# A change to a kernel

A Trainium2 kernel in raw Bass. Each change is traced through the code before it is run; then its result is given, and at the end why.

## The inputs

From the reference program:

~~~python
D_MODEL = 1024
BATCH = 1
SEQ = 1024
DEPTH = 1
ATTN_HEADS = 8
ATTN_HEAD_DIM = 64
ATTN_V_DIM = 2 * ATTN_HEAD_DIM
ROPE_THETA = 500000.0
ROPE_DIM = ATTN_HEAD_DIM // 4
Q_BLOCK = 128
GMLP_WIDTH = D_MODEL
GMLP_GROUPS = 8
GMLP_GROUP_DIM = GMLP_WIDTH // GMLP_GROUPS
GMLP_CHUNK = 128
PEER_HEADS = 8
PEER_KEYS = 128
PEER_EXPERTS = PEER_KEYS * PEER_KEYS
PEER_TOPK = 16
PEER_QDIM = 256
PEER_HALF = PEER_QDIM // 2
PEER_TOKEN_BLOCK = 128
NORM_EPS = 1e-6
N_MOD = 6
Q_COLS = ATTN_HEADS * 2 * ATTN_HEAD_DIM
K_COLS = ATTN_HEADS * 2 * ATTN_HEAD_DIM
V_COLS = ATTN_HEADS * ATTN_V_DIM
Z_COLS = 2 * GMLP_WIDTH
GATE_COLS = 2 * D_MODEL
IN_COLS = Q_COLS + K_COLS + V_COLS + Z_COLS + GATE_COLS
SPLITS = [Q_COLS, Q_COLS + K_COLS, Q_COLS + K_COLS + V_COLS, Q_COLS + K_COLS + V_COLS + Z_COLS]
kernel_name = "hybrid_diffattn_gmlp_peer_encoder"
~~~

The reference program's inputs, by name, type and shape:

~~~text
x: float32 [1, 1024, 1024]
c: float32 [1, 1024]
positions: int32 [1, 1024]
w_ada: float32 [1, 1024, 6144]
b_ada: float32 [1, 6144]
g_pre_mix: float32 [1, 1024]
g_post_mix: float32 [1, 1024]
w_in: float32 [1, 1024, 7168]
lambda_q1: float32 [1, 64]
lambda_k1: float32 [1, 64]
lambda_q2: float32 [1, 64]
lambda_k2: float32 [1, 64]
g_subln: float32 [1, 128]
w_attn_branch: float32 [1, 1024, 1024]
gmlp_ln_g: float32 [1, 1024]
gmlp_ln_b: float32 [1, 1024]
w_spatial: float32 [1, 8, 128, 128]
b_spatial: float32 [1, 8, 128]
w_gmlp_branch: float32 [1, 1024, 1024]
w_out: float32 [1, 1024, 1024]
g_pre_ffn: float32 [1, 1024]
g_post_ffn: float32 [1, 1024]
w_peer_q: float32 [1, 1024, 2048]
peer_sub_keys: float32 [1, 8, 2, 128, 128]
peer_u: float32 [1, 16384, 1024]
peer_v: float32 [1, 16384, 1024]
~~~

## The kernel

This version passes the check below. Parts that the changes do not touch are left out, as marked.

~~~python
import math
from contextlib import ExitStack
import numpy as np
import concourse.bass as bass
from concourse import mybir
F32 = mybir.dt.float32
F32R = mybir.dt.float32r
F16 = mybir.dt.float16
I32 = mybir.dt.int32
U32 = mybir.dt.uint32
ALU = mybir.AluOpType
ACT = mybir.ActivationFunctionType
AXX = mybir.AxisListType.X
P = 128
T = 1024
D = 1024
KT = D // P
TB = T // P
HALF = 512
HEADS = 8
MAP_DIM = 64
TOPK = 16
SIDES = 2 * HEADS
KEYS = 128
NMOD = 6 * KT
EPS = 1e-6
LAMBDA_INIT = 0.8 - 0.6 * math.exp(-0.3 * 0)
SCALE = MAP_DIM ** -0.5
ROPE_DIM = MAP_DIM // 4
ROPE_THETA = 500000.0
LOWEST = -3.0e38
# ... lines 32 to 38 stand in the diff
        self.nc, self.a = nc, a
        self.ctx = ExitStack()
        self.stage_sems = []
    def sb(self, ctx, name, shape, dt=F32):
        return ctx.enter_context(self.nc.sbuf_tensor(name, shape, dt))
    def sem(self, name):
        self.stage_sems.append(self.nc.alloc_semaphore(name=name))
        return self.stage_sems[-1]
    def stage_end(self):
        self.nc.all_engine_barrier()
        self.nc.clear_and_free_semaphores(self.stage_sems)
        self.nc.all_engine_barrier()
        self.stage_sems = []
    def scratch(self, name, shape):
        return self.nc.dram_tensor(name, shape, F32, kind="Internal").ap()
    def build(self):
        nc = self.nc
        with self.ctx:
            c = self.ctx
            self.ident = self.sb(c, "ident", [P, P])
# ... lines 59 to 63 left out
            self.coef = self.sb(c, "coef", [P, 4 * KT])
            self.lam = self.sb(c, "lam", [P, 1])
            self.psum = c.enter_context(nc.psum_tensor("psum", [P, 8, HALF], F32))
            self.gate_scr = self.scratch("gate_scratch", [2 * KT, P, T])
            self.u_scr = self.scratch("gelu_u_scratch", [KT, P, T])
# ... lines 69 to 78 stand in the diff
                hi = self.sb(acts, "in_hi", [P, KT, T], F32R)
                lo = self.sb(acts, "in_lo", [P, KT, T], F32R)
                with ExitStack() as rope_scope:
                    self.cos = self.sb(rope_scope, "cos", [P, T])
                    self.sin = self.sb(rope_scope, "sin", [P, T])
                    self.rotate = self.sb(rope_scope, "rotate", [P, P])
                    with ExitStack() as s:
                        x = self.sb(s, "x", [P, KT, T])
                        self.conditioning(x)
                        self.rms_modulate("pre_mix", x, self.coef[:, 0:KT], self.mod[:, 0:KT], hi, lo)
                        self.stage_end()
                    self.attention(hi, lo)
                    self.stage_end()
                self.gmlp_and_gates(hi, lo)
                self.stage_end()
                with ExitStack() as mixing:
                    wide = self.sb(mixing, "mixed", [P, KT, T])
                    self.branches(wide, hi, lo)
                    self.stage_end()
                    total = self.sb(mixing, "out_total", [P, T])
                    self.out_projection(wide, hi, lo, total)
                    self.stage_end()
                    x1 = self.sb(mixing, "x1", [P, KT, T])
                    self.add_normed("mix", wide, self.coef[:, KT:2 * KT], self.a["xT"].rearrange("(k p) t -> p k t", p=P), x1,
                                    self.x1_scr.rearrange("k p t -> p k t"), total=total, squares_too=True)
                    self.rms_modulate("pre_ffn", x1, self.coef[:, 2 * KT:3 * KT], self.mod[:, 3 * KT:4 * KT], hi, lo, summed_before=True)
                    self.stage_end()
                lists = [far.enter_context(nc.sbuf_tensor(name, [P, NG, P], dt, side="right"))
# ... lines 107 to 116 stand in the diff
        nc, a = self.nc, self.a
        NBUF = 4
        NOW = 2 * KT
        x_loaded = self.sem("x_loaded")
# ... lines 121 to 129 left out
        with ExitStack() as s:
            ada = self.sb(s, "ada", [P, NBUF, 2, D])
            cb = self.sb(s, "cb", [P, D])
            junk = self.sb(s, "junk", [P, 2, D])
# ... lines 134 to 141 left out
            with nc.Block() as block:
                @block.sync
                def _(sp):
                    sp.dma_start(cb[:], a["c"].to_broadcast([P, D])).then_inc(small, 16)
                    sp.dma_start(self.ident[:], a["ident"]).then_inc(small, 16)
# ... lines 147 to 169 left out
                def _(dve):
# ... lines 171 to 178 left out
                    for i in range(2):
                        dve.tensor_tensor_reduce(out=junk[:, i, 0:MAP_DIM], in0=lams[:, 2 * i], in1=lams[:, 2 * i + 1],
                                                 scale=1.0, scalar=0.0, op0=ALU.mult, op1=ALU.add,
# ... lines 182 to 217 left out
        for half in range(2):
            last = pe.matmul(to[half], self.ones_head[:], diag[:, half * HALF:(half + 1) * HALF], start=True, stop=True)
        return last
    def mean_square(self, name, src, rstd, sq, total=None, summed_before=False):
        nc, ps = self.nc, self.psum
# ... lines 223 to 229 left out
        spread = self.sem(f"{name}_spread")
# ... lines 231 to 278 left out
    def square_means(self, pe, bank, squares, ones, first=0):
# ... lines 280 to 285 left out
    def rms_modulate(self, name, x, gain, shift, hi, lo, summed_before=False):
# ... lines 287 to 291 left out
        with ExitStack() as s:
# ... lines 293 to 295 left out
            with nc.Block() as block:
                @block.vector
                def _(dve):
                    def scale(k):
# ... lines 300 to 315 left out
    def product3(self, pe, out, w_hi, w_lo, x_hi, x_lo, start, stop):
        pe.matmul(out, w_hi, x_hi, start=start, stop=False)
        pe.matmul(out, w_hi, x_lo, start=False, stop=False)
        return pe.matmul(out, w_lo, x_hi, start=False, stop=stop)
    def projection(self, name, wt, first, x_hi, x_lo, tiles, act_out=None, dve_out=None, pe_after=None, dve_after=None, pool_program=None,
# ... lines 321 to 330 left out
        with ExitStack() as c:
# ... lines 332 to 346 left out
            with nc.Block() as block:
# ... lines 348 to 367 left out
                def _(act):
                    def split(j, s):
                        act.wait_ge(loaded[s], j * 8 + (16 - 8 * s))
                        act.wait_ge(product, j + 1)
                        act.activation(flat(w_hi, s), raw[:, s], ACT.Copy).then_inc(w_hi_done, 1)
# ... lines 373 to 393 left out
                def _(dve):
                    dve.sem_inc(w_split, 2)
                    def split(j, s):
                        dve.wait_ge(w_hi_done, j + 1)
                        dve.tensor_tensor(flat(w_lo, s), raw[:, s], flat(w_hi, s).bitcast(F32), ALU.subtract).then_inc(w_split, 1)
# ... lines 399 to 473 left out
    def attention(self, h_hi, h_lo):
        nc, w = self.nc, self.a["w_in"]
        ps = self.psum
# ... lines 477 to 480 left out
        KK, QQ, VV = range(3)
# ... lines 482 to 497 left out
        mixed = self.sem("att_mixed")
        a_turned = self.sem("att_a_turned")
        a_hi_done = self.sem("att_a_hi")
        a_split = self.sem("att_a_split")
# ... lines 502 to 504 left out
        with ExitStack() as c:
# ... lines 506 to 546 left out
            SPLITS = {0: (QQ, 0), 2: (VV, 0), 4: (KK, 1)}
# ... lines 548 to 813 left out
        nc, a, ps = self.nc, self.a, self.psum
# ... lines 815 to 823 left out
        dotted = self.sem("gates_dotted")
# ... lines 825 to 916 left out
    def spatial(self, zv, rstd, w, bias, tables):
        nc, a, ps = self.nc, self.a, self.psum
# ... lines 919 to 926 left out
        v_hi_done = self.sem("spatial_v_hi")
        v_split = self.sem("spatial_v_split")
        mixed = self.sem("spatial_mixed")
        biased = self.sem("spatial_biased")
        gated = self.sem("spatial_gated")
        u_loaded = [self.sem(f"spatial_u_loaded{s}") for s in range(2)]
# ... lines 933 to 936 left out
        with ExitStack() as c:
# ... lines 938 to 944 left out
            with nc.Block() as block:
# ... lines 946 to 1014 left out
                def _(pe):
# ... lines 1016 to 1024 left out
                    def mix(j, s):
                        pe.wait_ge(v_split, j + 1)
                        pe.wait_ge(biased, j + 1)
                        for k in range(TB):
                            cols = slice(k * P, (k + 1) * P)
# ... lines 1030 to 1051 left out
    def head_norm(self, o, hi, lo):
        nc, ps = self.nc, self.psum
# ... lines 1054 to 1060 left out
        spread = self.sem("head_spread")
# ... lines 1062 to 1116 left out
    def load_gates(self, gate, first, g_loaded, also=lambda pool, it, s: None):
# ... lines 1118 to 1125 left out
    def attention_branch(self, wide, x_hi, x_lo, sg_hi, sg_lo):
        g_loaded = [self.sem(f"attn_gate_loaded{i}") for i in range(2)]
# ... lines 1128 to 1153 left out
    def spatial_branch(self, wide, x_hi, x_lo, m_hi, m_lo):
        g_loaded = [self.sem(f"spat_gate_loaded{i}") for i in range(2)]
# ... lines 1156 to 1193 left out
    def add_normed(self, name, y, coef, base_dram, x1, dst_dram, total=None, squares_too=False):
        nc, ps = self.nc, self.psum
# ... lines 1196 to 1201 left out
        with ExitStack() as c:
# ... lines 1203 to 1209 left out
            with nc.Block() as block:
# ... lines 1211 to 1217 left out
                def _(dve):
                    def scale(k):
# ... lines 1220 to 1255 left out
    def token_rows(self, h2_hi, h2_lo):
        nc, ps = self.nc, self.psum
# ... lines 1258 to 1260 left out
        with ExitStack() as c:
            rows = self.sb(c, "h2_rows", [P, 2, D])
            to = [ps[:, 2 * s:2 * s + 2].rearrange("p b t -> p (b t)") for s in range(2)]
            with nc.Block() as block:
                @block.tensor
                def _(pe):
                    for g in range(NG):
                        if g >= 2:
                            pe.wait_ge(copied, g - 1)
                        tok = slice((ND + g) * P, (ND + g + 1) * P)
# ... lines 1271 to 1276 left out
                def _(act):
                    for g in range(NG):
# ... lines 1279 to 1281 left out
                        act.activation(rows[:, g % 2], to[g % 2], ACT.Copy).then_inc(copied, 1)
                        act.wait_ge(copied, g + 1)
                        act.dma_start(self.h2_scr[g], rows[:, g % 2]).then_inc(stored[g % 2], 16)
                    for s in range(2):
                        act.wait_ge(stored[s], 16 * (NG // 2))
    def side_tops(self, h2_hi, h2_lo, vals, idxs):
        nc, a, ps = self.nc, self.a, self.psum
# ... lines 1289 to 1297 left out
        with ExitStack() as c:
# ... lines 1299 to 1301 left out
            with nc.Block() as block:
# ... lines 1303 to 1306 left out
                def _(act):
                    act.wait_ge(keys_loaded, 16)
                    act.activation(k_hi[:], k_raw[:], ACT.Copy).then_inc(keys_hi_done, 1)
                @block.vector
                def _(dve):
                    dve.wait_ge(keys_hi_done, 1)
                    dve.tensor_tensor(k_lo[:], k_raw[:], k_hi[:].bitcast(F32), ALU.subtract).then_inc(keys_split, 1)
# ... lines 1314 to 1319 left out
            def act_out(act, j, s, acc, emptied):
                act.wait_ge(scored, j + 1)
                act.activation(q_hi[:, s], acc, ACT.Copy).then_inc(q_hi_done, 1)
            def dve_out(dve, j, s, acc, emptied):
                dve.wait_ge(q_hi_done, j + 1)
                dve.tensor_tensor(q_lo[:, s], acc, q_hi[:, s].bitcast(F32), ALU.subtract).then_inc(emptied, 1)
            def top(dve, j, s):
# ... lines 1327 to 1351 left out
                assert n[0] == NTOPS
            def pe_after(pe, j, s, emptied):
# ... lines 1354 to 1357 left out
                for b in range(TB):
                    q = slice(b * P, (b + 1) * P)
# ... lines 1360 to 1368 left out
            self.projection("rq", a["w_peer"], 0, h2_hi, h2_lo, SIDES, act_out=act_out, dve_out=dve_out,
                            pe_after=pe_after, dve_after=top)
    def up_and_lists(self, vals, idxs, h2_hi, h2_lo, expert_at, expert_of, weight_of, dots):
        nc, a, ps = self.nc, self.a, self.psum
        SEL = HEADS * TOPK
        GROUP, QUAD = 8, 4
# ... lines 1375 to 1384 stand in the diff
        exp_out = self.sem("sc_exp_out")
        chosen = self.sem("sc_chosen")
        turned = self.sem("sc_turned")
        listed = self.sem("sc_listed")
# ... lines 1389 to 1395 left out
        u_loaded = [self.sem(f"sc_u_loaded{s}") for s in range(2)]
        u_hi_done = self.sem("sc_u_hi")
        u_split = self.sem("sc_u_split")
        hidden = self.sem("sc_hidden")
        gelu_done = self.sem("sc_gelu")
        h_stored = [self.sem(f"sc_h_stored{s}") for s in range(2)]
        hid = [ps[:, s] for s in range(2)]
        U_RING = 4
        TAIL = C - LATE
        PER_CHUNK = EARLY_DOTS // TAIL
        EXP_AT, CHOSEN_AT, TURN_AT, LIST_AT = 4, 9, 11, 14
        rows_loaded = [self.sem(f"sc_rows_loaded{s}") for s in range(2)]
        u_got = [self.sem(f"sc_u_got{r}") for r in range(U_RING)]
        dotted = self.sem("sc_dotted")
        SPLITS = 4
        u_hi = [h2_hi[:, 2 * r:2 * r + 2, HALF:T] for r in range(SPLITS)]
        u_lo = [h2_lo[:, 2 * r:2 * r + 2, HALF:T] for r in range(SPLITS)]
        with ExitStack() as c:
# ... lines 1414 to 1432 left out
            u_raw = self.sb(c, "sc_u_raw", [P, 2, D])
            gelu = self.sb(c, "sc_gelu_t", [P, 2, HALF])
            rows = [w[:].rearrange("k s g n -> k (s g n)").bitcast(F32) for w in (away, second)]
            flat_cand = (cand[:].rearrange("p h a b -> p (h a b)"), cand2[:].rearrange("p h c -> p (h c)"))
            u_rows = [flat_cand[r // 2][:, r % 2 * D:(r % 2 + 1) * D] for r in range(U_RING)]
            with nc.Block() as block:
                @block.sync
                def _(sp):
                    dst = self.route_scr.rearrange("i j (b t) -> b j i t", t=P)
                    def load(j):
                        if j >= C:
                            return
                        if j >= 2:
                            sp.wait_ge(u_split, j - 1)
                        sp.dma_start(u_raw[:, j % 2], a["peer_uT"][j]).then_inc(u_loaded[j % 2], 16)
# ... lines 1448 to 1453 left out
                    for b in range(ND + 1):
                        if b == ND:
                            sp.wait_ge(onehots, ND * GROUPS)
                            sp.dma_start(rows[0], self.h2_scr[0]).then_inc(rows_loaded[0], 16)
                        if b:
                            sp.wait_ge(staged, QUADS * b)
                        if b == ND:
                            sp.dma_start(rows[1], self.h2_scr[1]).then_inc(rows_loaded[1], 16)
# ... lines 1462 to 1469 left out
                    for s in range(2):
                        sp.wait_ge(h_stored[s], 16 * (C // 2))
                @block.gpsimd
                def _(pool):
                    pool.iota(iota16[:], [[1, TOPK]], base=0, channel_multiplier=0, allow_small_or_imprecise_dtypes=True).then_inc(iotas, 1)
                    pool.iota(key_of[:], [[1, KEYS]], base=0, channel_multiplier=0, allow_small_or_imprecise_dtypes=True).then_inc(iotas, 1)
                    every_u = self.u_rows.rearrange("i j d -> (i j) d")
                    def fetch_u(n):
                        r = n % U_RING
                        if n >= U_RING:
                            pool.wait_ge(dotted, n - U_RING + 1)
                        pool.indirect_dma_start(u_rows[r], None, every_u,
                                                bass.IndirectOffsetOnAxis(ap=expert_at[:, n // P, n % P:n % P + 1], axis=0)).then_inc(u_got[r], 16)
                    for j in range(C):
                        s, r = j % 2, j % SPLITS
                        pool.wait_ge(u_hi_done, j + 1)
                        pool.tensor_tensor(u_lo[r], u_raw[:, s].rearrange("p (h n) -> p h n", h=2), u_hi[r].bitcast(F32), ALU.subtract).then_inc(u_split, 1)
                        if j >= LATE + SPLITS - 1:
                            if j == LATE + SPLITS - 1:
                                pool.wait_ge(listed, NG)
# ... lines 1490 to 1494 left out
                def _(dve):
# ... lines 1496 to 1502 left out
                    def routing(n, part):
# ... lines 1504 to 1560 left out
                        elif part == 9:
# ... lines 1562 to 1566 left out
                            to = weight if g < 0 else weight_of[:, g].rearrange("p (h k) -> p h k", k=TOPK)
# ... lines 1568 to 1605 left out
                    def dot(n):
# ... lines 1607 to 1609 left out
                        dve.wait_ge(u_got[r], 16 * (n // U_RING + 1))
                        dve.tensor_tensor_reduce(out=u_rows[r], in0=u_rows[r], in1=rows[g], scale=1.0, scalar=0.0,
                                                 op0=ALU.mult, op1=ALU.add, accum_out=dots[:, g, n % P:n % P + 1]).then_inc(dotted, 1)
# ... lines 1613 to 1617 left out
                    dve.wait_ge(listed, NG)
                    for n in range(EARLY_DOTS):
                        dot(n)
                    dve.wait_ge(dotted, EARLY_DOTS)
                @block.scalar
                def _(act):
                    def split(j):
                        s = j % 2
                        act.wait_ge(u_loaded[s], 16 * (j // 2 + 1))
                        act.activation(u_hi[j % SPLITS], u_raw[:, s].rearrange("p (h n) -> p h n", h=2), ACT.Copy).then_inc(u_hi_done, 1)
                    def chunk(j):
                        s = j % 2
                        act.wait_ge(hidden, j + 1)
                        if j >= 2:
                            act.wait_ge(h_stored[s], 16 * (j // 2))
                        act.activation(gelu[:, s], hid[s], ACT.Gelu_apprx_tanh).then_inc(gelu_done, 1)
                        act.wait_ge(gelu_done, j + 1)
                        act.dma_start(self.h_scr[j], gelu[:, s]).then_inc(h_stored[s], 16)
# ... lines 1636 to 1651 left out
                    for b in range(ND):
# ... lines 1653 to 1664 left out
                        for q in range(GROUPS):
                            for quad in (2 * q, 2 * q + 1):
                                act.wait_ge(matrices, b * QUADS + quad + 1)
                                act.activation(stage[:, :, quad * QUAD:(quad + 1) * QUAD].rearrange("j i t -> j t i"),
                                               ps[:, 4 + quad % 4].rearrange("j (t i) -> j t i", i=KEYS), ACT.Copy).then_inc(staged, 1)
# ... lines 1670 to 1680 left out
                def _(pe):
                    def piece(j, k):
                        s, r = j % 2, j % SPLITS
                        if k == 0:
                            pe.wait_ge(u_split, j + 1)
                            if j >= 2:
                                pe.wait_ge(gelu_done, j - 1)
                        part, cols = k // 4, slice((k % 4) * P, (k % 4 + 1) * P)
                        last = self.product3(pe, hid[s], u_hi[r][:, part, cols], u_lo[r][:, part, cols], h2_hi[:, k, 0:HALF], h2_lo[:, k, 0:HALF],
                                             k == 0, k == KT - 1)
                        if k == KT - 1:
                            last.then_inc(hidden, 1)
                    for b in range(ND):
                        for i in range(AHEAD):
                            for k in range(KT):
                                piece(b * PER_BLOCK + i, k)
# ... lines 1697 to 1699 left out
                        for i in range(3):
                            last = pe.transpose(ps[:, 4, i * P:(i + 1) * P], picks[:, i], self.ident[:])
                        last.then_inc(turned, 1)
                        for q in range(GROUPS):
                            for unit in range(UNITS * q, UNITS * (q + 1)):
                                piece(b * PER_BLOCK + AHEAD + unit // KT, unit % KT)
                            pe.wait_ge(onehots, b * GROUPS + q + 1)
                            s = q % 2
                            for half in range(2):
# ... lines 1709 to 1713 left out
                                for t in range(QUAD):
                                    to = ps[:, 4 + quad % 4, t * KEYS:(t + 1) * KEYS]
                                    tok = half * QUAD + t
                                    pe.matmul(to, second[:, s, tok], w_hi[:, s, tok], start=True, stop=False)
                                    last = pe.matmul(to, second[:, s, tok], w_lo[:, s, tok], start=False, stop=True)
                                last.then_inc(matrices, 1)
                            if q == TURN_AT:
                                pe.wait_ge(chosen, 2 * b + 2)
                                if b >= 2:
                                    pe.wait_ge(listed, b - 1)
                                pe.transpose(ps[:, 2 + b % 2, 0:P], picks[:, 0], self.ident[:]).then_inc(turned, 1)
# ... lines 1725 to 1742 stand in the diff
        a_hi_done = self.sem("ex_a_hi")
        a_split = self.sem("ex_a_split")
        v_hi_done = self.sem("ex_v_hi")
        v_split = self.sem("ex_v_split")
        summed = self.sem("ex_summed")
        added = self.sem("ex_added")
        zeroed = self.sem("ex_zeroed")
        dotted = self.sem("ex_dotted")
# ... lines 1751 to 1796 stand in the diff
                    every_u = self.u_rows.rearrange("i j d -> (i j) d")
                    def fetch_u(n):
# ... lines 1799 to 1804 stand in the diff
                        r = m % V_RING
                        if m >= V_RING:
                            pool.wait_ge(mixed, m - V_RING + 1)
                        for lane in range(LANES):
# ... lines 1809 to 1866 stand in the diff
                            to = y[:, n, 0:HALF]
                            dve.wait_ge(summed, pair * KT + n + 1)
                            dve.tensor_tensor(to, to, ps[:, n % 4], ALU.add).then_inc(added, 1)
                    def gates(b):
                        dve.wait_ge(curved, b + 1)
                        dve.tensor_tensor(curve[:], curve[:], weight_of[:, b], ALU.mult).then_inc(gated, 1)
                    for j in range(C):
                        s, ring = j % 2, j % 4
                        if j % SEG == 0:
                            gates(j // SEG)
# ... lines 1877 to 1883 stand in the diff
                        if j == 2:
                            dve.wait_ge(zeroed, 2)
                        if j >= 2:
                            add(j // 2 - 1, tiles[0:1])
# ... lines 1888 to 1898 stand in the diff
                            add(j // 2 - 1, tiles[2:3])
                        for n in next_dots[2:3]:
                            dot(n)
                        if j >= 2:
                            add(j // 2 - 1, tiles[3:4])
                        for n in next_dots[3:4]:
                            dot(n)
                    add(C // 2 - 1, range(KT))
                @block.tensor
                def _(pe):
# ... lines 1909 to 1940 stand in the diff
                        for n in range(KT):
                            d = slice(n * P, (n + 1) * P)
                            if pair or n >= 4:
# ... lines 1944 to 1957 stand in the diff
def _columns(v):
    return np.asarray(v).reshape(-1, P).T
def kernel(**inputs):
    import concourse.bacc as bacc
# ... lines 1962 to 1965 left out
    half = ROPE_DIM // 2
# ... lines 1967 to 1973 left out
    arrays = {
# ... lines 1975 to 1977 left out
        "w_adaT": x["w_ada"][0].T.reshape(NMOD, P, D).transpose(1, 0, 2),
# ... lines 1979 to 1982 left out
        "ident": np.eye(P, dtype=np.float32),
# ... lines 1984 to 2003 left out
~~~

## The check

Each version is built for the chip and then run in the instruction-level simulator with its race detector on. The run must end, and the outputs must be finite and agree with the reference within bounds. A version can fail by a data race, a semaphore race, a deadlock, NaN or inf, wrong values, a read of memory that it has not written, or a refusal by the build. The simulator fills memory that was never written with NaN and refuses most reads of bytes that still belong to an earlier tile. The race detector takes semaphore waits and drains, with what follows from them, as order. Queue order serves between TensorE's matmuls and transposes, except in the row-tile case below; on another engine it does not order a compute instruction's write after an earlier compute instruction's read, whatever the distance. It also counts as data races, when nothing orders them, two engines on one PSUM bank and 32-partition quadrant, reads included; two matmuls from different row tiles of one tiling mode into one bank and quadrant; and two Pool instructions in which different Q7 cores both read or both write the same 16 partitions, the cores being counted from each operand's start partition. A wait on an engine's compute instruction covers its earlier compute instructions. Most reads of SBUF or PSUM bytes last written under another tensor's name are refused, padding included.

## Change 1, to the kernel above

~~~diff
--- before.py
+++ after.py
@@ -32,7 +32,8 @@
 WEIGHT_SCALE = 2.0 ** 14
 ND = 4
 NG = TB - ND
-EARLY_DOTS = 144
+EARLY_DOTS = 160
+EARLY_UPS = 64
 Q0, K0, V0, ZU0, ZV0, GA0, GG0 = 0, 8, 16, 24, 32, 40, 48
 class Layer:
     def __init__(self, nc, a):
@@ -69,10 +70,11 @@
             self.o_scr = self.scratch("attention_scratch", [HEADS, P, T])
             self.sg_scr = self.scratch("spatial_scratch", [KT, P, T])
             self.x1_scr = self.scratch("residual_scratch", [KT, P, T])
-            self.h_scr = self.scratch("hidden_scratch", [KEYS, P, HALF])
+            self.h_scr = self.scratch("hidden_scratch", [EARLY_UPS, P, HALF])
             self.route_scr = self.scratch("route_scratch", [KEYS, P, HALF])
             self.h2_scr = self.scratch("token_rows_scratch", [NG, P, D])
             self.u_rows = self.scratch("u_rows_scratch", [KEYS, P, D])
+            self.y_scr = self.scratch("y_scratch", [NG - 1, P, KT, P])
             self.b_ada = self.sb(c, "b_ada", [P, NMOD])
             far = c.enter_context(ExitStack())
             with ExitStack() as acts:
@@ -107,10 +109,9 @@
                          for name, dt in (("expert_at", U32), ("expert_of", U32), ("weight_of", F32))]
                 lists.append(far.enter_context(nc.sbuf_tensor("dots", [P, 2, P], F32, side="right")))
                 self.route(hi, lo, lists)
-            y = self.sb(c, "y", [P, KT, T])
-            self.experts(y, *lists)
-            self.stage_end()
-            far.close()
+                y = far.enter_context(nc.sbuf_tensor("y", [P, KT, T], F32, side="right"))
+                self.experts(hi, lo, y, *lists)
+                self.stage_end()
             self.finish(y)
             self.stage_end()
     def conditioning(self, x):
@@ -1375,10 +1376,10 @@
         PIECES = 8
         GROUPS = P // GROUP
         QUADS = P // QUAD
-        PER_BLOCK = 20
+        PER_BLOCK = 8
         AHEAD = 6
         UNITS = KT * (PER_BLOCK - AHEAD) // GROUPS
-        C = KEYS
+        C = EARLY_UPS
         LATE = ND * PER_BLOCK
         chain = self.sem("sc_chain")
         exp_in = self.sem("sc_exp_in")
@@ -1725,18 +1726,44 @@
                     for j in range(LATE, C):
                         for k in range(KT):
                             piece(j, k)
-    def experts(self, y, expert_at, expert_of, weight_of, dots):
+    def experts(self, h2_hi, h2_lo, y, expert_at, expert_of, weight_of, dots):
         nc, a, ps = self.nc, self.a, self.psum
         C = KEYS
         SEG = C // NG
+        SPAN = SEG // 2
         DOTS = P // SEG
         DOT_CHUNKS = (NG * P - EARLY_DOTS) // DOTS
+        DOT_PAIRS = DOT_CHUNKS // 2
+        FUSED = C - EARLY_UPS
         LANES = 4
         U_RING, V_RING = 4, 2
+        chunk_of, up_at, up_of = [], [], {}
+        for pair in range(C // 2):
+            twice = (pair + 1) * (FUSED - DOT_PAIRS) // DOT_PAIRS > pair * (FUSED - DOT_PAIRS) // DOT_PAIRS
+            for i in range(2):
+                j = 2 * pair + i
+                if pair < DOT_PAIRS and (i == 1 or twice):
+                    up_of[j] = len(up_at)
+                    chunk_of.append(EARLY_UPS + len(up_at))
+                    up_at.append(j)
+                else:
+                    chunk_of.append(j - len(up_at))
+        assert len(up_at) == FUSED and sorted(chunk_of) == list(range(C))
+        h_loads = [0, 0]
+        h_count = []
+        for j in range(C):
+            h_loads[j % 2] += j not in up_of
+            h_count.append(h_loads[j % 2])
         g_loaded = [self.sem(f"ex_g_loaded{i}") for i in range(2)]
         h_loaded = [self.sem(f"ex_h_loaded{i}") for i in range(2)]
         v_loaded = [self.sem(f"ex_v_loaded{i}") for i in range(2)]
-        rows_loaded = [self.sem(f"ex_rows_loaded{i}") for i in range(2)]
+        u_loaded = self.sem("ex_u_loaded")
+        u_hi_done = self.sem("ex_u_hi")
+        u_split = self.sem("ex_u_split")
+        hidden = self.sem("ex_hidden")
+        gelu_done = self.sem("ex_gelu")
+        rows_loaded = self.sem("ex_rows_loaded")
+        next_rows_loaded = self.sem("ex_next_rows_loaded")
         u_got = [self.sem(f"ex_u_got{i}") for i in range(U_RING)]
         v_got = [self.sem(f"ex_v_got{i}") for i in range(V_RING)]
         weighted = self.sem("ex_weighted")
@@ -1751,46 +1778,71 @@
         curved = self.sem("ex_curved")
         gated = self.sem("ex_gated")
         gates_turned = self.sem("ex_gates_turned")
+        gates_held = self.sem("ex_gates_held")
         spaced = self.sem("ex_spaced")
         mixed = self.sem("ex_mixed")
         row_copied = self.sem("ex_row_copied")
         row_turned = self.sem("ex_row_turned")
         row_placed = self.sem("ex_row_placed")
+        y_stored = self.sem("ex_y_stored")
+        y_back = self.sem("ex_y_back")
         with ExitStack() as c:
-            v_raw = self.sb(c, "v_raw", [P, 2, D])
             v_hi = self.sb(c, "v_hi", [P, 4, D], F32R)
             v_lo = self.sb(c, "v_lo", [P, 4, D], F32R)
             g = self.sb(c, "g", [P, 2, HALF])
             h = self.sb(c, "h", [P, 2, HALF])
-            act_hi = self.sb(c, "act_hi", [P, 4, HALF], F32R)
-            act_lo = self.sb(c, "act_lo", [P, 4, HALF], F32R)
-            rows = self.sb(c, "ex_rows", [P, 2, D])
             u_rows = self.sb(c, "ex_u_rows", [P, U_RING, D])
             v_rows = self.sb(c, "ex_v_rows", [P, V_RING * LANES, D])
             curve = self.sb(c, "ex_curve", [P, P])
-            spread = self.sb(c, "ex_spread", [P, (P + 1) * 32])
+            gates_t = self.sb(c, "ex_gates_t", [P, P])
+            spread = self.sb(c, "ex_spread", [P, (LANES * SPAN + 1) * 32])
             row = self.sb(c, "ex_row", [P, D])
-            gate_t = ps[:, 6, 0:P]
+            u_hi = [h2_hi[:, 2 * r:2 * r + 2, HALF:T] for r in range(2)]
+            u_lo = [h2_lo[:, 2 * r:2 * r + 2, HALF:T] for r in range(2)]
+            act_hi = [h2_hi[:, 4 + r, HALF:T] for r in range(4)]
+            act_lo = [h2_lo[:, 4 + r, HALF:T] for r in range(4)]
+            rows = y[:, 0:2, HALF:T]
+            u_raw = y[:, 2:4, HALF:T]
+            v_raw = [y[:, 4 + 2 * s:6 + 2 * s, HALF:T] for s in range(2)]
+            halves = lambda w: w.rearrange("p (h n) -> p h n", h=2)
+            gate_ps = ps[:, 6, 0:P]
+            turn_ps = ps[:, 6]
+            hid = ps[:, 7]
             row_ps = ps[:, 4:6].rearrange("p b t -> p (b t)")
-            turn_ps = ps[:, 6:8].rearrange("p b t -> p (b t)")
             on = 31
             with nc.Block() as block:
                 @block.sync
                 def _(sp):
-                    for g2 in range(1, 3):
-                        sp.dma_start(rows[:, g2 % 2], self.h2_scr[g2]).then_inc(rows_loaded[g2 % 2], 16)
+                    def load_u(i):
+                        if i >= FUSED:
+                            return
+                        if i:
+                            sp.wait_ge(u_split, i)
+                        sp.dma_start(u_raw, a["peer_uT"][EARLY_UPS + i].rearrange("p (h n) -> p h n", h=2)).then_inc(u_loaded, 16)
+                    load_u(0)
+                    sp.dma_start(rows, self.h2_scr[1].rearrange("p (h n) -> p h n", h=2)).then_inc(rows_loaded, 16)
                     for j in range(C):
                         s = j % 2
-                        if j == SEG:
-                            sp.wait_ge(dotted, 2 * P - EARLY_DOTS)
-                            sp.dma_start(rows[:, 1], self.h2_scr[3]).then_inc(rows_loaded[1], 16)
                         if j >= 2:
                             sp.wait_ge(a_split, j - 1)
-                        sp.dma_start(g[:, s], self.route_scr[j]).then_inc(g_loaded[s], 16)
-                        sp.dma_start(h[:, s], self.h_scr[j]).then_inc(h_loaded[s], 16)
+                        sp.dma_start(g[:, s], self.route_scr[chunk_of[j]]).then_inc(g_loaded[s], 16)
+                        if j not in up_of:
+                            sp.dma_start(h[:, s], self.h_scr[chunk_of[j]]).then_inc(h_loaded[s], 16)
                         if j >= 2:
                             sp.wait_ge(v_split, j - 1)
-                        sp.dma_start(v_raw[:, s], a["peer_v"][j]).then_inc(v_loaded[s], 16)
+                        sp.dma_start(v_raw[s], a["peer_v"][chunk_of[j]].rearrange("p (h n) -> p h n", h=2)).then_inc(v_loaded[s], 16)
+                        if j == 0:
+                            load_u(1)
+                            load_u(2)
+                        if j - 2 in up_of:
+                            load_u(up_of[j - 2] + 3)
+                    sp.wait_ge(v_split, C)
+                    sp.wait_ge(u_split, FUSED)
+                    sp.wait_ge(dotted, NG * P - EARLY_DOTS)
+                    sp.wait_ge(y_stored, 16 * (NG - 1))
+                    for b in range(NG - 1):
+                        sp.dma_start(y[:, :, HALF + b * P:HALF + (b + 1) * P], self.y_scr[b]).then_inc(y_back, 16)
+                    sp.wait_ge(y_back, 16 * (NG - 1))
                 @block.gpsimd
                 def _(pool):
                     every_v = a["peer_v"].rearrange("i j d -> (i j) d")
@@ -1799,6 +1851,8 @@
                         r, i = n % U_RING, n - EARLY_DOTS
                         if i >= U_RING:
                             pool.wait_ge(dotted, i - U_RING + 1)
+                        if n % P == U_RING - 1 and n // P > 1:
+                            pool.dma_start(rows, self.h2_scr[n // P].rearrange("p (h n) -> p h n", h=2)).then_inc(next_rows_loaded, 16)
                         pool.indirect_dma_start(u_rows[:, r], None, every_u,
                                                 bass.IndirectOffsetOnAxis(ap=expert_at[:, n // P, n % P:n % P + 1], axis=0)).then_inc(u_got[r], 16)
                     def fetch_v(m):
@@ -1809,58 +1863,108 @@
                             t = lane * 32 + m % 32
                             pool.indirect_dma_start(v_rows[:, r * LANES + lane], None, every_v,
                                                     bass.IndirectOffsetOnAxis(ap=expert_of[:, m // 32, t:t + 1], axis=0)).then_inc(v_got[r], 16)
+                    def split_low(i):
+                        if i >= FUSED:
+                            return
+                        pool.wait_ge(u_hi_done, i + 1)
+                        pool.tensor_tensor(u_lo[i % 2], u_raw, u_hi[i % 2].bitcast(F32), ALU.subtract).then_inc(u_split, 1)
+                    for i in range(2):
+                        split_low(i)
                     for j in range(C):
+                        if j in up_of:
+                            split_low(up_of[j] + 2)
                         if j < DOT_CHUNKS:
                             for i in range(DOTS):
                                 fetch_u(EARLY_DOTS + j * DOTS + i)
                         fetch_v(j)
                 @block.scalar
                 def _(act):
+                    def split(i):
+                        if i >= FUSED:
+                            return
+                        act.wait_ge(u_loaded, 16 * (i + 1))
+                        if i >= 2:
+                            act.wait_ge(hidden, i - 1)
+                        act.activation(u_hi[i % 2], u_raw, ACT.Copy).then_inc(u_hi_done, 1)
+                    def bend(j):
+                        i = up_of[j]
+                        act.wait_ge(hidden, i + 1)
+                        if j >= 2:
+                            act.wait_ge(weighted, j - 1)
+                        act.activation(h[:, j % 2], hid, ACT.Gelu_apprx_tanh).then_inc(gelu_done, 1)
+                        split(i + 2)
                     def parts(j):
                         s, ring = j % 2, j % 4
                         if j >= 4:
                             act.wait_ge(summed, KT * (j // 2 - 1))
                         act.wait_ge(weighted, j + 1)
-                        act.activation(act_hi[:, ring], g[:, s], ACT.Copy).then_inc(a_hi_done, 1)
+                        act.activation(act_hi[ring], g[:, s], ACT.Copy).then_inc(a_hi_done, 1)
                         act.wait_ge(v_loaded[s], 16 * (j // 2 + 1))
-                        act.activation(v_hi[:, ring], v_raw[:, s], ACT.Copy).then_inc(v_hi_done, 1)
+                        act.activation(halves(v_hi[:, ring]), v_raw[s], ACT.Copy).then_inc(v_hi_done, 1)
                     def row_out(b):
                         act.wait_ge(mixed, 32 * (b + 1))
+                        if b:
+                            act.wait_ge(y_stored, 16 * b)
                         act.activation(row[:], row_ps, ACT.Copy).then_inc(row_copied, 1)
-                    def place_row(b):
-                        act.wait_ge(row_turned, b + 1)
-                        tok = slice(HALF + b * P, HALF + (b + 1) * P)
-                        act.activation(y[:, :, tok], turn_ps.rearrange("p (k t) -> p k t", t=P), ACT.Copy).then_inc(row_placed, 1)
+                    def place_row(b, half):
+                        act.wait_ge(row_turned, 2 * b + half + 1)
+                        if b < NG - 1:
+                            act.activation(row[:, half * HALF:(half + 1) * HALF], turn_ps, ACT.Copy).then_inc(row_placed, 1)
+                            if half:
+                                act.wait_ge(row_placed, 2 * b + 2)
+                                act.dma_start(self.y_scr[b], row[:].rearrange("p (k t) -> p k t", t=P)).then_inc(y_stored, 16)
+                        else:
+                            act.activation(y[:, 4 * half:4 * half + 4, HALF + b * P:HALF + (b + 1) * P],
+                                           turn_ps.rearrange("p (k t) -> p k t", t=P), ACT.Copy).then_inc(row_placed, 1)
                     def gates_curve(b):
                         if b:
                             act.wait_ge(dotted, P * (b + 1) - EARLY_DOTS)
                         act.activation(curve[:], dots[:, b % 2], ACT.Gelu_apprx_tanh).then_inc(curved, 1)
+                    def space(b, part):
+                        if b or part:
+                            act.wait_ge(mixed, 32 * b + SPAN * part)
+                        to = spread[:, on:on + 32 * LANES * SPAN].rearrange("p (l m w) -> p l m w", l=LANES, w=32)[:, :, :, 0:1].rearrange("p l m w -> p l (m w)")
+                        act.activation(to, gates_t[:].rearrange("p (l m) -> p l m", l=LANES)[:, :, part * SPAN:(part + 1) * SPAN], ACT.Copy).then_inc(spaced, 1)
                     def gates_in(b):
                         if b:
                             row_out(b - 1)
                         act.wait_ge(gates_turned, b + 1)
+                        if b:
+                            act.wait_ge(spaced, 2 * b)
+                        act.activation(gates_t[:], gate_ps, ACT.Copy).then_inc(gates_held, 1)
                         act.wait_ge(zeroed, 1)
-                        act.activation(spread[:, on:on + 32 * P].rearrange("p (t w) -> p t w", w=32)[:, :, 0:1].rearrange("p t w -> p (t w)"),
-                                       gate_t, ACT.Copy).then_inc(spaced, 1)
+                        act.wait_ge(gates_held, b + 1)
+                        space(b, 0)
                         if b:
-                            place_row(b - 1)
+                            place_row(b - 1, 0)
+                    for i in range(2):
+                        split(i)
                     for j in range(C):
                         if j % SEG == 0:
                             gates_curve(j // SEG)
+                        if j in up_of:
+                            bend(j)
                         parts(j)
                         if j % SEG == 1:
                             gates_in(j // SEG)
+                        if j > SEG and j % SEG == 2:
+                            place_row(j // SEG - 1, 1)
+                        if j % SEG == SPAN + 1:
+                            space(j // SEG, 1)
                     row_out(NG - 1)
-                    place_row(NG - 1)
+                    place_row(NG - 1, 0)
+                    place_row(NG - 1, 1)
                 @block.vector
                 def _(dve):
                     dve.memset(spread[:], 0.0).then_inc(zeroed, 1)
                     def dot(n):
                         r, b, i = n % U_RING, n // P, n - EARLY_DOTS
-                        if i == 0 or n % P == 0:
-                            dve.wait_ge(rows_loaded[b % 2], 16 * (b // 3 + 1))
+                        if i == 0:
+                            dve.wait_ge(rows_loaded, 16)
+                        elif n % P == 0:
+                            dve.wait_ge(next_rows_loaded, 16 * (b - 1))
                         dve.wait_ge(u_got[r], 16 * (i // U_RING + 1))
-                        dve.tensor_tensor_reduce(out=u_rows[:, r], in0=u_rows[:, r], in1=rows[:, b % 2], scale=1.0, scalar=0.0,
+                        dve.tensor_tensor_reduce(out=halves(u_rows[:, r]), in0=halves(u_rows[:, r]), in1=rows, scale=1.0, scalar=0.0,
                                                  op0=ALU.mult, op1=ALU.add, accum_out=dots[:, b % 2, n % P:n % P + 1]).then_inc(dotted, 1)
                     def add(pair, tiles):
                         for n in tiles:
@@ -1877,7 +1981,10 @@
                         if j == 0:
                             dve.memset(y[:, :, 0:HALF], 0.0).then_inc(zeroed, 1)
                         dve.wait_ge(g_loaded[s], 16 * (j // 2 + 1))
-                        dve.wait_ge(h_loaded[s], 16 * (j // 2 + 1))
+                        if j in up_of:
+                            dve.wait_ge(gelu_done, up_of[j] + 1)
+                        else:
+                            dve.wait_ge(h_loaded[s], 16 * h_count[j])
                         dve.scalar_tensor_tensor(g[:, s], g[:, s], 1.0 / WEIGHT_SCALE, h[:, s], ALU.mult, ALU.mult).then_inc(weighted, 1)
                         tiles = range(4 * (j % 2), 4 * (j % 2) + 4)
                         next_dots = range(EARLY_DOTS + j * DOTS, EARLY_DOTS + (j + 1) * DOTS) if j < DOT_CHUNKS else range(0)
@@ -1888,11 +1995,11 @@
                         for n in next_dots[0:1]:
                             dot(n)
                         dve.wait_ge(a_hi_done, j + 1)
-                        dve.tensor_tensor(act_lo[:, ring], g[:, s], act_hi[:, ring].bitcast(F32), ALU.subtract).then_inc(a_split, 1)
+                        dve.tensor_tensor(act_lo[ring], g[:, s], act_hi[ring].bitcast(F32), ALU.subtract).then_inc(a_split, 1)
                         if j >= 2:
                             add(j // 2 - 1, tiles[1:2])
                         dve.wait_ge(v_hi_done, j + 1)
-                        dve.tensor_tensor(v_lo[:, ring], v_raw[:, s], v_hi[:, ring].bitcast(F32), ALU.subtract).then_inc(v_split, 1)
+                        dve.tensor_tensor(halves(v_lo[:, ring]), v_raw[s], halves(v_hi[:, ring]).bitcast(F32), ALU.subtract).then_inc(v_split, 1)
                         for n in next_dots[1:2]:
                             dot(n)
                         if j >= 2:
@@ -1909,32 +2016,49 @@
                     def turn_gates(b):
                         pe.wait_ge(gated, b + 1)
                         if b >= 2:
-                            pe.wait_ge(row_placed, b - 1)
-                        pe.transpose(gate_t, curve[:], self.ident[:]).then_inc(gates_turned, 1)
-                    def turn_row(b):
+                            pe.wait_ge(row_placed, 2 * (b - 1))
+                        pe.transpose(gate_ps, curve[:], self.ident[:]).then_inc(gates_turned, 1)
+                    def turn_row(b, half):
                         pe.wait_ge(row_copied, b + 1)
-                        pe.wait_ge(spaced, min(b + 2, NG))
+                        pe.wait_ge(gates_held, min(b + 2, NG))
+                        if half:
+                            pe.wait_ge(row_placed, 2 * b + 1)
+                        for k in range(4):
+                            at = (4 * half + k) * P
+                            last = pe.transpose(turn_ps[:, k * P:(k + 1) * P], row[:, at:at + P], self.ident[:])
+                        last.then_inc(row_turned, 1)
+                    def up(j):
+                        if j not in up_of:
+                            return
+                        i = up_of[j]
+                        pe.wait_ge(u_split, i + 1)
+                        if i:
+                            pe.wait_ge(gelu_done, i)
                         for k in range(KT):
-                            last = pe.transpose(turn_ps[:, k * P:(k + 1) * P], row[:, k * P:(k + 1) * P], self.ident[:])
-                        last.then_inc(row_turned, 1)
+                            part, cols = k // 4, slice((k % 4) * P, (k % 4 + 1) * P)
+                            last = self.product3(pe, hid, u_hi[i % 2][:, part, cols], u_lo[i % 2][:, part, cols], h2_hi[:, k, 0:HALF], h2_lo[:, k, 0:HALF],
+                                                 k == 0, k == KT - 1)
+                        last.then_inc(hidden, 1)
                     def mix(m, half):
                         r, at = m % V_RING, m % 32
                         if half == 0:
                             pe.wait_ge(v_got[r], 16 * LANES * (m // V_RING + 1))
-                            if at == 0:
-                                pe.wait_ge(spaced, m // 32 + 1)
-                                if m:
-                                    pe.wait_ge(row_copied, m // 32)
+                            if at % SPAN == 0:
+                                pe.wait_ge(spaced, m // SPAN + 1)
+                            if at == 0 and m:
+                                pe.wait_ge(row_copied, m // 32)
                         for lane in range(LANES):
-                            t = lane * 32 + at
-                            first = 32 * t + on - at
+                            first = 32 * (lane * SPAN + at % SPAN) + on - at
                             last = pe.matmul(ps[lane * 32:(lane + 1) * 32, 4 + half], spread[:, first:first + 32],
                                              v_rows[:, r * LANES + lane, half * HALF:(half + 1) * HALF], start=at == 0, stop=at == 31)
                         if half == 1:
                             last.then_inc(mixed, 1)
+                    turn_gates(0)
+                    for j in range(3):
+                        up(j)
                     for pair in range(C // 2):
                         m = 2 * pair
-                        if m % SEG == 0:
+                        if m and m % SEG == 0:
                             turn_gates(m // SEG)
                         pe.wait_ge(a_split, 2 * pair + 2)
                         pe.wait_ge(v_split, 2 * pair + 2)
@@ -1944,14 +2068,19 @@
                                 pe.wait_ge(added, pair * KT + n - 3)
                             for i in range(2):
                                 ring = (2 * pair + i) % 4
-                                last = self.product3(pe, ps[:, n % 4], v_hi[:, ring, d], v_lo[:, ring, d], act_hi[:, ring], act_lo[:, ring],
+                                last = self.product3(pe, ps[:, n % 4], v_hi[:, ring, d], v_lo[:, ring, d], act_hi[ring], act_lo[ring],
                                                      i == 0, i == 1)
                             last.then_inc(summed, 1)
-                            if n == 0 and m and m % SEG == 0:
-                                turn_row(m // SEG - 1)
+                            if n % 4 == 0 and m and m % SEG == 0:
+                                turn_row(m // SEG - 1, n // 4)
                             if n % 2:
                                 mix(m + n // 4, n // 2 % 2)
-                    turn_row(NG - 1)
+                            if n == 1:
+                                up(m + 3)
+                            if n == 6:
+                                up(m + 4)
+                    turn_row(NG - 1, 0)
+                    turn_row(NG - 1, 1)
 def _tiles(w):
     n = w.shape[1] // P
     return np.ascontiguousarray(w.reshape(KT, P, n, P).transpose(2, 1, 0, 3)).reshape(n, P, KT * P)
~~~

### Trace

1. Hunks in diff order.
- Constants: `EARLY_DOTS` 144 to 160; `EARLY_UPS = 64`.
- Scratch: `h_scr` shrinks to 64 chunks; `y_scr` [3, P, 8, P] is new.
- `y` moves to the right side of SBUF and is allocated before `experts`. `hi`/`lo` stay live.
- `up_and_lists`: `PER_BLOCK` 8, `C` 64.
- `experts`: 64 fused up-projections; `chunk_of`, `up_of`, `h_count`. `rows`, `u_raw`, `v_raw` become views of y's upper half, and `u_hi/lo`, `act_hi/lo` views of h2's upper half. `spread` is halved, `gates_t` is new; bank 7 is `hid`, bank 6 serves gates and row turns.
- sync, gpsimd, scalar, vector and tensor programs follow suit, with new semaphores for u, hidden, gelu, gates_held, rows and y.

2. Space, in bytes per partition. hi+lo 65536, y 32768, three lists 6144, dots 1024. In `experts`: v_hi+v_lo 32768, g+h 8192, u_rows 16384, v_rows 32768, curve+gates_t 1024, spread (4·16+1)·32·4 = 8320, row 4096; sum 103552. Total 209024. The Trainium skill (SBUF page) gives about 208 KiB = 212992, leaving 3968. Seen outer tensors are ident 512, coef 128, b_ada 192 and a small lam. Lines 59 to 63 are left out; five tensors of at most 512 each would fit. Tight, not refuted.

3. `up_and_lists` with C = 64. LATE = 32, TAIL = 32, PER_CHUNK = 5, UNITS = 8·2//16 = 1. Per block, 6 chunks go ahead and units 0..15 make 2 more: 8, as required. Early dot 159 has g = 1, within the two row buffers and `dots[:, 2]`. `h_stored` ends at 16·32 per slot. Pool's fetch loop, the ACT schedule and the remainder fetches are left out; the printed formulas divide exactly.

4. Chunk map. DOT_CHUNKS = 352/4 = 88, DOT_PAIRS = 44, FUSED = 64. `twice` holds for 20 of 44 pairs, first pair 2. So `up_at` starts 1, 3, 4, 5, 7, 8?; pair 3 gives 80//44 = 1 and is not twice, pair 4 gives 2 and is. It therefore reads 1, 3, 4, 5, 7, 8, 9. Total is 44+20 = 64, and the assert holds. Non-fused chunks read `h_scr` 0..63, in range. `h_count` counts loads per slot, including j itself, so the wait matches.

5. Startup: can it lock? ACT `split(0)` needs load_u(0), Pool split_low(0) gives u_split 1, and sync, past j=0's loads, issues load_u(1); `split(1)` follows. u_split 2 releases load_u(2). Then `gates_curve(0)`, DVE `gates(0)` and PE `turn_gates(0)` go. PE up(1) has i=0 and needs u_split 1. bend(1) gets hidden 1, writes h slot 1, and split(2) finds load 2. No cycle.

6. Steady state, pair p, m = 2p. up(m+3) at n=1 needs at most bend(m+2). ACT gets there past parts(m+1), which needs summed 8(p-1) and weighted(m+1); PE has already waited `a_split` m+2. up(m+4) at n=6 needs at most bend(m+3), past parts(m+2): summed 8p, which pairs 0..p-1 give, and weighted(m+2), which needs DVE through m+1, whose adds belong to pair p-1. Does bend's tail `split(i+2)` block? Its load is issued by sync at chunk(i-1)+2, at most m+2 for bend(m+1), needing a_split and v_split of chunk m, both after parts(m). Pool's split_low(i+1) sits at chunk(i-1), after `fetch_v(m-1)`, which needs mixed m-2. Everything points backward.

7. End of the fused run: the last loads have `i >= FUSED` and return. Pool and ACT use the same test, so u_loaded, u_hi_done and u_split all stop at 64.

8. u buffers. `u_raw` is single: load i waits u_split i, after Pool's read, which waited for ACT's. `u_hi[i%2]` is rewritten after hidden i-1, thus after up(i-2) and Pool's read. `hid` is reused after `gelu_done` i. u slots use k 0..3, act slots k 4..7, and up reads only columns 0:HALF. Disjoint.

9. h slot: DMA j waits a_split j-1, ACT's bend waits weighted j-1; both cover the read by chunk j-2, and DVE waited on whichever writer came before.

10. `rows` is single; is group 2 loaded over a live group 1? Pool issues it in fetch_u(259), i = 99, after `dotted` 96, covering n = 160..255. Dot 256 waits next_rows_loaded 16, and fetches 256..258 need only dotted 93..95. At n = 387 the wait is 224 dots, up to 383; dot 384 waits 32. Closed.

11. Dots against gates: curve b needs dotted 96, 224, 352, reached in chunks 23, 55, 87, before 32, 64, 96. dots slot 1 is rewritten from chunk 56, after DVE waited curved 2.

12. spread: q = lane·16 + at%16, window start 32q+31-at. at=31 gives q≥15; q=63, at=15 starts at 2032 and ends at 2064. At at=16, lane 0 starts at 15. The value at 32q+31 falls at column `at`; neighbours 32 away lie outside. `space(b,1)` waits mixed 32b+16 and mix at m=32b+16 waits spaced 2b+2. ACT reaches that at j=m+1, which depends only on pair p-1 PE work. gates_t is rewritten after spaced 2b.

13. Bank 6. turn_gates(b) waits row_placed 2(b-1), both halves of row b-2. For b=1, gated 2 implies curved 2, issued after ACT's gates_in(0) read. turn_row half 0 waits gates_held b+2 (final: 4), which also follows the earlier placement on ACT; half 1 waits row_placed 2b+1. Does ACT's place_row wait lock PE? Half 0 (ACT j=m+1) needs PE n=0, before mix and up(m+3). Half 1 (ACT j=m+2, after bend and parts) needs n=4; up(m+3) at n=1 needs only bend(m+2), and up(m+4) is at n=6. It closes.

14. `row` in place: half 0 overwrites columns 0:512 after row_turned, while half 1 reads 512:1024. The store waits row_placed 2b+2, and the next `row_out` waits y_stored 16(b+1). The layout (k t) matches `y_scr`.

15. y's upper half at the end. Sync waits v_split 128, u_split 64, dotted 352, y_stored 48, then writes columns 512..895. ACT's last row writes 896..1023 after mixed 128, hence after all v_split, u_split and its own dotted wait. All upper columns are written, disjointly; y_back 48 is awaited.

16. Operands: the `halves` views are 3-D with equal shapes [P,2,512]; `tensor_tensor_reduce` keeps a [P,1] accumulator over all elements. The Pool subtract uses SBUF only. The mix matmuls keep full K, so there are no row tiles; quadrants differ by lane in banks 4 and 5, and row_copied guards the restart.

17. No fault stands. The riskiest new access is the reuse of y's upper half, closed by sync's four final waits; for rows, by `dotted` ahead of fetch 259. Remaining doubt: about 4 KB of space for the outer tensors and the hidden ACT schedule of `up_and_lists`. The forecast is a pass.

Verdict before the run: it passes the check (chance of passing: 77 in 100).

### Result

The version passed the check. It also gave the right result on a Trainium2 chip.

## Why change 1 passed

A near version deadlocked:

~~~text
DeadlockException: Deadlock detected!
simulate(): machine quiescent with 54 timeline(s) still parked — deadlock:
  core 0 I-16311: parked on SemWait { wait: SyncWait { sync_type: semaphore, id: 121, ant_name: Some("ex_a_split"), wait_mode: sem_ge_imm, wait_value: Some(35), wait_reg: None }, receive_overhead_ns: 0 }
  core 0 I-17850: parked on SemWait { wait: SyncWait { sync_type: semaphore, id: 107, ant_name: Some("ex_u_hi"), wait_mode: sem_ge_imm, wait_value: Some(27), wait_reg: None }, receive_overhead_ns: 35 }
[cut]
~~~

From that version to this one:

~~~diff
--- before.py
+++ after.py
@@ -1938,5 +1938,4 @@
                         if b:
                             place_row(b - 1, 0)
-                            place_row(b - 1, 1)
                     for i in range(2):
                         split(i)
@@ -1949,4 +1948,6 @@
                         if j % SEG == 1:
                             gates_in(j // SEG)
+                        if j > SEG and j % SEG == 2:
+                            place_row(j // SEG - 1, 1)
                         if j % SEG == SPAN + 1:
                             space(j // SEG, 1)
~~~

The place most likely to break is the second half of each row turn. `place_row(b, 1)` waits for `row_turned` 2b+2, which PE raises only at n = 4 of the pair, after `if n == 1: up(m + 3)`.

The near version called it inside `gates_in`, at ACT j = 33. There m = 32, and chunks 33, 34 and 35 hold up-projections 23, 24 and 25. `up(35)` waits for `gelu_done` 25, which `bend(34)` raises. ACT would reach `bend(34)` only after `place_row(0, 1)`, so ACT and PE wait on each other.

The message fits. `ex_u_hi` at 27 is Pool's `split_low(26)`, issued at j = 34 and fed by the `split(i + 2)` in `bend(34)`. `ex_a_split` at 35 is likely sync at j = 36, needing chunk 34. The ACT and PE waits are not among the printed lines; they are traced from the code.

This version places half 1 under `j % SEG == 2`, after `bend(34)` and `parts(34)`. PE's n = 4 product also needs `added` 129, which DVE gives at j = 34 from `tiles[0:1]`, so nothing points forward. Half 0 may stay in `gates_in`, because it is turned at n = 0, before any `up` of that pair.

The deciding rule comes from the code: each engine issues in order, and a wait must not need work behind itself.

The trace in hindsight. The forecast was right. Step 13 decided it: half 1 sits at j = m+2 "after bend and parts", and `up(m+3)` "needs only bend(m+2)".

Step 7 is false in "u_loaded, u_hi_done and u_split all stop at 64": `u_loaded` stops at 16·64 = 1024.

Step 13 is false in one case, "(final: 4), which also follows the earlier placement on ACT". `gates_held` 4 comes before `place_row(2, 0)`; for the last row `row_copied` 4 gives the order.

Step 2 guessed at left-out tensors and step 3 rested on left-out schedules. The pass settles both doubts: the build had the space, and `up_and_lists` ran to its end.

To carry over. When a wait on one engine's output is split into halves produced at different points of that engine's loop, list what the producer waits for between those points, and place the second wait after the consumer's work that feeds them.
